# A change to a kernel

A Trainium2 kernel in Tile for eight cores. Each change is traced through the code before it is run; then its result is given, and at the end why.

## The inputs

From the reference program:

~~~python
D_MODEL = 1024
BATCH = 1
SEQ = 2048
DEPTH = 1
SSM_WIDTH = D_MODEL // 2
SSM_GROUP = 16
SSM_GROUPS = SSM_WIDTH // SSM_GROUP
SSM_STATE = 64
ATTN_HEADS = 8
ATTN_HEAD_DIM = 64
ATTN_WIDTH = ATTN_HEADS * ATTN_HEAD_DIM
Q_BLOCK = 128
LN_EPS = 1e-5
DEEPNORM_ALPHA = (2.0 * DEPTH) ** 0.25
DEEPNORM_BETA = (8.0 * DEPTH) ** -0.25
IN_SPLITS = (SSM_WIDTH, SSM_WIDTH, ATTN_WIDTH, ATTN_WIDTH, ATTN_WIDTH, ATTN_HEADS,
             ATTN_WIDTH, D_MODEL, D_MODEL)
IN_COLS = sum(IN_SPLITS)
kernel_name = "hybrid_s5_fox_gated_deepnorm"
~~~

## The kernel

This version passes the check below. Parts that the changes do not touch are left out, as marked.

~~~python
import math
from contextlib import ExitStack
from concourse import bass, mybir
from concourse.masks import make_identity
F32 = mybir.dt.float32
BF = mybir.dt.bfloat16
ACT = mybir.ActivationFunctionType
OP = mybir.AluOpType
AX = mybir.AxisListType
S8 = ("core_a", "core_b", "hbm")
ALPHA = 2.0 ** 0.25
LN_EPS = 1e-5
MAGIC = 12582912.0
NEG = -1.0e30
GROUPS = [list(range(8))]
TWO_PI = 2 * math.pi * (1 - 2e-7)
def input_shard_spec():
    return {
        "w_ada": (None, None, S8),
        "b_ada": (None, S8),
        "lam_re": (None, S8, None),
        "lam_im": (None, S8, None),
# ... lines 23 to 28 left out
    }
def kernel(tc, ins, outs):
    nc = tc.nc
    st = ExitStack()
    with st:
        st.enter_context(nc.allow_non_contiguous_dma("small parameter loads"))
        st.enter_context(nc.allow_low_precision("bf16 compute"))
        st.enter_context(tc.manual_schedule())
        _body(tc, nc, ins, outs[0], st)
def _body(tc, nc, ins, out, st):
    V, A, G, T, SP = nc.vector, nc.scalar, nc.gpsimd, nc.tensor, nc.sync
    cst = st.enter_context(tc.sbuf_pool(name="cst", bufs=1))
    big = st.enter_context(tc.sbuf_pool(name="big", bufs=1))
    tmp = st.enter_context(tc.sbuf_pool(name="tmp", bufs=2))
    psm = st.enter_context(tc.psum_pool(name="psm", bufs=3))
    psx = st.enter_context(tc.psum_pool(name="psx", bufs=2))
    pss = st.enter_context(tc.psum_pool(name="pss", bufs=2))
    pso = st.enter_context(tc.psum_pool(name="pso", bufs=1))
    SZ = {F32: 4, BF: 2}
    cur = [0]
    place = {}
    def bt(name, shape, dt, at=None):
        n = SZ[dt]
        for d in shape[1:]:
            n *= d
        n = (n + 31) // 32 * 32
        if at is None:
            off = cur[0]
            cur[0] += n
        else:
            off = place[at[0]] + at[1]
        place[name] = off
        return big.tile(list(shape), dt, name=name, offset=off)
    def mm(shape=(128, 512), dt=F32):
        return psm.tile(list(shape), dt, name="mm", tag="mm")
    def ct(name, shape, dt=F32):
        return cst.tile(list(shape), dt, name=name)
    def sync_dep(later, earlier):
        tc.add_manual_dep(later.ins, earlier.ins.name,
                          mybir.DependencyInfo(mybir.DependencyClass.Sync, mybir.DependencyReason.DATA), reason="pace")
    modr = bt("modr", [16, 384], F32)
    qkr = bt("qkr", [128, 2, 8, 256], BF)
# ... lines 71 to 74 left out
    x_sb = bt("x_sb", [128, 2, 1024], BF)
    wada = bt("wada", [128, 8, 384], BF)
    wqk = bt("wqk", [128, 8, 1024], BF)
    wxs0 = bt("wxs0", [128, 8, 512], BF)
# ... lines 79 to 81 left out
    wg = bt("wg", [128, 8, 2048], BF)
    zs = bt("zs", [128, 4, 256], BF)
    za = bt("za", [64, 8, 256], BF)
    gt = bt("gt", [128, 16, 256], BF)
    place["dead"] = cur[0]
    cur[0] += 8192
    qks = bt("qks", [64, 2, 8, 256], BF)
    cT = ct("cT", [128, 8], BF)
    SP.dma_start(out=cT[:], in_=ins["c"][0, :].rearrange("(p k) -> p k", k=8))
    wada_v = ins["w_ada"][0, :, :].rearrange("(p k) n -> p k n", k=8)
    A.dma_start(out=wada[:], in_=wada_v)
    bada = ct("bada", [1, 384], BF)
    SP.dma_start(out=bada[:], in_=ins["b_ada"][:, :])
    pid = nc.sync.partition_id()
    for b in range(2):
        SP.dma_start(out=x_sb[:, b, :], in_=ins["x"][0, bass.ds(pid * 128 + b * 1024, 128), :])
    win = ins["w_in"][0].rearrange("(k p) n -> p k n", p=128)
    for i in range(4):
        SP.dma_start(out=wqk[:, 2 * i:2 * i + 2], in_=win[:, 2 * i:2 * i + 2, 1024:2048])
    lr = ct("lr", [128, 4], BF)
    li = ct("li", [128, 4], BF)
    ldt = ct("ldt", [128, 4], BF)
    A.dma_start(out=ldt[:], in_=ins["log_dt"][0, :].partition_broadcast(128))
    for h in range(2):
        A.dma_start(out=lr[h * 64:(h + 1) * 64, :], in_=ins["lam_re"][0, :, :].rearrange("g n -> n g"))
        A.dma_start(out=li[h * 64:(h + 1) * 64, :], in_=ins["lam_im"][0, :, :].rearrange("g n -> n g"))
    bfb = ct("bfb", [128, 8], BF)
    A.dma_start(out=bfb[:], in_=ins["b_f"][0, :].partition_broadcast(128))
    wl = []
    wl.append(SP.dma_start(out=wvf[:, 0:4], in_=win[:, 0:4, 2048:2568]))
    wl.append(SP.dma_start(out=wvf[:, 4:8], in_=win[:, 4:8, 2048:2568]))
    wl.append(SP.dma_start(out=wxs0[:, 0:4], in_=win[:, 0:4, 0:512]))
    wl.append(SP.dma_start(out=wxs0[:, 4:8], in_=win[:, 4:8, 0:512]))
    B1 = ct("B1", [128, 4, 16], BF)
    B2 = ct("B2", [128, 4, 16], BF)
    G.dma_start(out=B1[0:64], in_=ins["ssm_b_re"][0].rearrange("g n h -> n g h"))
    G.dma_start(out=B1[64:128], in_=ins["ssm_b_im"][0].rearrange("g n h -> n g h"))
    G.dma_start(out=B2[0:64], in_=ins["ssm_b_im"][0].rearrange("g n h -> n g h"))
    G.dma_start(out=B2[64:128], in_=ins["ssm_b_re"][0].rearrange("g n h -> n g h"))
    cnat = ct("cnat", [64, 2, 64], BF)
    G.dma_start(out=cnat[:, 0, :], in_=ins["ssm_c_re"][0].rearrange("g h n -> (g h) n"))
    G.dma_start(out=cnat[:, 1, :], in_=ins["ssm_c_im"][0].rearrange("g h n -> (g h) n"))
    d16 = ct("d16", [16, 4], BF)
    G.dma_start(out=d16[:], in_=ins["ssm_d"][0, :].rearrange("(g h) -> h g", g=4))
    def paced(o, i):
        d = SP.dma_start(out=o, in_=i)
        sync_dep(d, wl[-2])
        wl.append(d)
    identf = ct("identf", [128, 128])
    make_identity(nc, identf[:])
    ident = ct("ident", [128, 128], BF)
    G.tensor_copy(ident[:], identf[:])
    onesf = ct("onesf", [128, 128])
    V.memset(onesf[:], 1.0)
    onesb = ct("onesb", [128, 128], BF)
    V.memset(onesb[:], 1.0)
    sel8 = ct("sel8", [16, 8])
    G.affine_select(out=sel8[:], in_=onesf[0:16, 0:8], pattern=[[-2, 8]], compare_op=OP.is_ge, fill=0.0, base=0, channel_multiplier=1)
    G.affine_select(out=sel8[:], in_=sel8[:], pattern=[[2, 8]], compare_op=OP.is_ge, fill=0.0, base=1, channel_multiplier=-1)
    mhalf = ct("mhalf", [128, 2])
    V.memset(mhalf[:], -0.5)
    one0 = ct("one0", [1, 2], BF)
# ... lines 144 to 146 left out
    V.memset(zb[:], 0.0)
    qa = qkr[:, 0].rearrange("p r (b f) -> p b r f", b=2)
    ka = qkr[:, 1].rearrange("p r (b f) -> p b r f", b=2)
    V.memset(qkr[64:128], 0.0)
    V.memset(qkr[64:65, 1], 1.0)
    V.memset(qkr[96:99, 0], 1.0)
    cf = ct("cf", [128, 8])
    A.activation(cf[:], cT[:], ACT.Tanh, scale=0.5)
    V.scalar_tensor_tensor(out=cf[:], in0=cf[:], scalar=1.0, in1=cT[:], op0=OP.add, op1=OP.mult)
    V.tensor_scalar(out=cf[:], in0=cf[:], scalar1=0.5, scalar2=None, op0=OP.mult)
    chl = ct("chl", [128, 8, 2], BF)
    V.tensor_copy(chl[:, :, 0], cf[:])
    V.tensor_tensor(out=chl[:, :, 1], in0=cf[:], in1=chl[:, :, 0], op=OP.subtract)
    pm = mm((2, 384))
    T.matmul(pm[:], lhsT=one0[:], rhs=bada[:], start=True, stop=False)
    for k in range(8):
        T.matmul(pm[:], lhsT=chl[:, k, :], rhs=wada[:, k, :], start=False, stop=(k == 7))
    mods = ct("mods", [2, 384])
    A.copy(mods[:], pm[:])
    shared = [modr[:], qkr[0:64], vr[:], xdr[:], yr[:], orv[0][:]]
    ccx = tc.collective(replica_groups=GROUPS, shared_outs=shared, sems=6)
    cc = ccx.__enter__()
    s_mod, s_qk, s_v, s_x, s_y, s_o = cc.sems
    inc = cc.remote_dma_broadcast_einops(modr[:], mods[:], remote_sem=s_mod, repeat="R p f -> S (R p) f")
    cc.wait_inc(s_mod, inc, acquire=[modr[:]])
    mv = ct("mv", [128, 2, 2])
    bst = ct("bst", [128, 2, 2, 6])
    for b in range(2):
        for c in range(2):
            V.bn_stats(bst[:, b, c, :], x_sb[:, b, c * 512:(c + 1) * 512])
        V.bn_aggr(mv[:, b, :], bst[:, b])
    rstd = ct("rstd", [128, 2])
    V.tensor_scalar(out=rstd[:], in0=mv[:, :, 1], scalar1=LN_EPS, scalar2=None, op0=OP.add)
    G.tensor_tensor(out=rstd[:], in0=rstd[:], in1=mhalf[:], op=OP.pow)
    nmr = ct("nmr", [128, 2])
    V.scalar_tensor_tensor(out=nmr[:], in0=mv[:, :, 0], scalar=-1.0, in1=rstd[:], op0=OP.mult, op1=OP.mult)
    dg = bt("dg", [128, 2, 4, 128], BF, at=("qks", 0))
    for b in range(2):
        for i, sc in enumerate((rstd, nmr)):
            V.tensor_scalar(out=dg[:, b, 2 * i, :], in0=identf[:], scalar1=sc[:, b:b + 1], scalar2=None, op0=OP.mult)
            V.scalar_tensor_tensor(out=dg[:, b, 2 * i + 1, :], in0=identf[:], scalar=sc[:, b:b + 1], in1=dg[:, b, 2 * i, :],
                                   op0=OP.mult, op1=OP.subtract)
    ptr = [mm((128, 2, 256)) for _ in range(3)] + [psx.tile([128, 2, 256], F32, name="px", tag="px")]
    for kp in range(4):
        for i in range(2):
            k = kp * 2 + i
            for b in range(2):
                o = ptr[kp][:, i, b * 128:(b + 1) * 128]
                xb = x_sb[:, b, k * 128:(k + 1) * 128]
                T.matmul(o, lhsT=xb, rhs=dg[:, b, 0, :], start=True, stop=False)
                T.matmul(o, lhsT=xb, rhs=dg[:, b, 1, :], start=False, stop=False)
                T.matmul(o, lhsT=onesb[:], rhs=dg[:, b, 2, :], start=False, stop=False)
                T.matmul(o, lhsT=onesb[:], rhs=dg[:, b, 3, :], start=False, stop=True)
    pst = psx.tile([128, 512], F32, name="px", tag="px")
    pstv = pst[:, 0:24].rearrange("p (b r) -> p b r", b=3)
    for b in range(3):
        T.matmul(pstv[:, b, :], lhsT=modr[:, b * 128:(b + 1) * 128], rhs=sel8[:], start=True, stop=True)
    tl = ct("tl", [128, 24])
    shsc = ct("shsc", [128, 8])
    V.tensor_copy(tl[:].rearrange("p (r b) -> p b r", b=3), pstv)
    V.tensor_scalar(out=shsc[:], in0=tl[:, 8:16], scalar1=1.0, scalar2=None, op0=OP.add)
    uT = bt("uT", [128, 8, 256], BF)
    u32 = bt("u32", [128, 8, 256], F32, at=("gt", 0))
    uL = bt("uL", [128, 8, 256], BF, at=("zs", 0))
    for dst in (uT, u32):
        for k in range(8):
            src = ptr[k // 2][:, k % 2, :]
            if k % 2:
                V.tensor_scalar(out=dst[:, k, :], in0=src, scalar1=shsc[:, k:k + 1], scalar2=tl[:, k:k + 1], op0=OP.mult, op1=OP.add)
            else:
                A.activation(dst[:, k, :], src, ACT.Identity, scale=shsc[:, k:k + 1], bias=tl[:, k:k + 1])
    for kp in range(4):
        G.tensor_tensor(out=uL[:, 2 * kp:2 * kp + 2, :], in0=u32[:, 2 * kp:2 * kp + 2, :], in1=uT[:, 2 * kp:2 * kp + 2, :], op=OP.subtract)
    zf = ct("zf", [128, 128])
    G.memset(zf[:], 0.0)
    mqk = ct("mqk", [128, 128], BF)
    G.affine_select(out=mqk[:], in_=zf[:], pattern=[[-1, 128]], compare_op=OP.is_ge, fill=NEG, base=0, channel_multiplier=1)
    mkq = ct("mkq", [128, 128], BF)
    G.affine_select(out=mkq[:], in_=zf[:], pattern=[[1, 128]], compare_op=OP.is_ge, fill=NEG, base=0, channel_multiplier=-1)
    triu = ct("triu", [128, 128])
    G.affine_select(out=triu[:], in_=onesf[:], pattern=[[1, 128]], compare_op=OP.is_ge, fill=0.0, base=0, channel_multiplier=-1)
    kio = ct("kio", [128, 9])
    G.iota(kio[:], pattern=[[1, 9]], base=0, channel_multiplier=0, allow_small_or_imprecise_dtypes=True)
    cio = ct("cio", [128, 257])
    G.iota(cio[:], pattern=[[1, 257]], base=0, channel_multiplier=0, allow_small_or_imprecise_dtypes=True)
    wxs = bt("wxs", [128, 8, 512], BF, at=("gt", 0))
    def wxs_perm(eng, k0, k1):
        for k in range(k0, k1):
            eng.tensor_copy(wxs[:, k, :].rearrange("p (j h g) -> p j g h", j=8, g=4),
                            wxs0[:, k, :].rearrange("p (j g h) -> p j g h", j=8, g=4))
    tb = {}
    def frac(t, r):
        V.tensor_scalar(out=r, in0=t, scalar1=MAGIC, scalar2=MAGIC, op0=OP.add, op1=OP.subtract)
        V.tensor_tensor(out=t, in0=t, in1=r, op=OP.subtract)
    def tables():
        dt_ = ct("dt_", [128, 4])
        A.activation(dt_[:], ldt[:], ACT.Exp)
        a_ = ct("a_", [128, 4])
        V.tensor_tensor(out=a_[:], in0=lr[:], in1=dt_[:], op=OP.mult)
# ... lines 246 to 250 left out
        V.scalar_tensor_tensor(out=f1[:], in0=li[:], scalar=1.0 / (2 * math.pi), in1=dt_[:], op0=OP.mult, op1=OP.mult)
        frac(f1[:], rnd[:, :, 0])
        V.tensor_tensor(out=ph[:], in0=f1[:].unsqueeze(2).to_broadcast([128, 4, 9]),
                        in1=kio[:].unsqueeze(1).to_broadcast([128, 4, 9]), op=OP.mult)
# ... lines 255 to 257 left out
        V.tensor_scalar(out=em1[:], in0=tn[:], scalar1=-1.0, scalar2=1.0, op0=OP.mult, op1=OP.add)
        V.reciprocal(em1[:], em1[:])
        V.scalar_tensor_tensor(out=em1[:], in0=tn[:], scalar=2.0, in1=em1[:], op0=OP.mult, op1=OP.mult)
        cs = ct("cs", [128, 4, 9])
        V.tensor_scalar(out=cs[:], in0=ph[:], scalar1=0.25, scalar2=None, op0=OP.add)
# ... lines 263 to 271 left out
        V.tensor_scalar(out=cosT[:], in0=sinT[:], scalar1=0.25, scalar2=None, op0=OP.add)
# ... lines 273 to 283 left out
        V.tensor_scalar(out=mg[:, :, 1], in0=em1[:], scalar1=1.0, scalar2=None, op0=OP.add)
        V.tensor_tensor(out=mg[:, :, 2], in0=mg[:, :, 1], in1=mg[:, :, 1], op=OP.mult)
        V.tensor_tensor(out=mg[:, :, 3:5], in0=mg[:, :, 1:3], in1=mg[:, :, 2:3].to_broadcast([128, 4, 2]), op=OP.mult)
        V.tensor_tensor(out=mg[:, :, 5:9], in0=mg[:, :, 1:5], in1=mg[:, :, 4:5].to_broadcast([128, 4, 4]), op=OP.mult)
        den = ct("den", [128, 4])
        t4 = ct("t4", [128, 4])
        V.tensor_tensor(out=den[:], in0=lr[:], in1=lr[:], op=OP.mult)
        V.tensor_tensor(out=t4[:], in0=li[:], in1=li[:], op=OP.mult)
        V.tensor_tensor(out=den[:], in0=den[:], in1=t4[:], op=OP.add)
        V.reciprocal(den[:], den[:])
        yield
        Pr = ct("Pr", [128, 4, 9])
        Pi = ct("Pi", [128, 4, 9])
        V.tensor_tensor(out=Pr[:], in0=mg[:], in1=cs[:], op=OP.mult)
        V.tensor_tensor(out=Pi[:], in0=mg[:], in1=sn[:], op=OP.mult)
        am1 = ct("am1", [128, 4])
        V.tensor_tensor(out=am1[:], in0=em1[:], in1=cs[:, :, 1], op=OP.mult)
        V.scalar_tensor_tensor(out=t4[:], in0=shf[:], scalar=-2.0, in1=shf[:], op0=OP.mult, op1=OP.mult)
        V.tensor_tensor(out=am1[:], in0=am1[:], in1=t4[:], op=OP.add)
        cr = ct("cr", [128, 4])
        ci = ct("ci", [128, 4])
        V.tensor_tensor(out=cr[:], in0=am1[:], in1=lr[:], op=OP.mult)
        V.tensor_tensor(out=t4[:], in0=Pi[:, :, 1], in1=li[:], op=OP.mult)
        V.tensor_tensor(out=cr[:], in0=cr[:], in1=t4[:], op=OP.add)
        V.tensor_tensor(out=cr[:], in0=cr[:], in1=den[:], op=OP.mult)
        V.tensor_tensor(out=ci[:], in0=Pi[:, :, 1], in1=lr[:], op=OP.mult)
        V.tensor_tensor(out=t4[:], in0=am1[:], in1=li[:], op=OP.mult)
        V.tensor_tensor(out=ci[:], in0=ci[:], in1=t4[:], op=OP.subtract)
        V.tensor_tensor(out=ci[:], in0=ci[:], in1=den[:], op=OP.mult)
        yield
        V.tensor_scalar(out=B2[0:64], in0=B2[0:64], scalar1=-1.0, scalar2=None, op0=OP.mult)
        X1 = ct("X1", [128, 4, 16])
        X2 = ct("X2", [128, 4, 16])
# ... lines 317 to 319 left out
        V.tensor_tensor(out=X1[:], in0=B1[:], in1=crb, op=OP.mult)
        V.tensor_tensor(out=X3[:], in0=B2[:], in1=cib, op=OP.mult)
        V.tensor_tensor(out=X1[:], in0=X1[:], in1=X3[:], op=OP.add)
        V.tensor_tensor(out=X2[:], in0=B2[:], in1=crb, op=OP.mult)
        V.tensor_tensor(out=X3[:], in0=B1[:], in1=cib, op=OP.mult)
        V.tensor_tensor(out=X2[:], in0=X2[:], in1=X3[:], op=OP.subtract)
        cn2 = ct("cn2", [64, 2, 128], BF)
        V.tensor_copy(cn2[:, 0, 0:64], cnat[:, 0, :])
        V.tensor_scalar(out=cn2[:, 0, 64:128], in0=cnat[:, 1, :], scalar1=-1.0, scalar2=None, op0=OP.mult)
        V.tensor_copy(cn2[:, 1, 0:64], cn2[:, 0, 64:128])
        V.tensor_scalar(out=cn2[:, 1, 64:128], in0=cnat[:, 0, :], scalar1=-1.0, scalar2=None, op0=OP.mult)
        yield
        pc = psx.tile([128, 2, 64], BF, name="px", tag="px")
# ... lines 333 to 336 left out
        pd = psx.tile([128, 4], F32, name="px", tag="px")
# ... lines 338 to 345 left out
        C2 = C12[:, 1, :].rearrange("p (g h) -> p g h", g=4)
        def bk(t, lo, hi):
            return t[:, :, lo:hi].unsqueeze(3).to_broadcast([128, 4, hi - lo, 16])
        def bh(t):
            return t.unsqueeze(2).to_broadcast([128, 4, 8, 16])
        prd = bt("prd", [128, 4, 8, 16], F32, at=("wada", 0))
        prd2 = bt("prd2", [128, 4, 8, 16], F32, at=("wada", 2048))
        PrR = ct("PrR", [128, 4, 8])
        PiR = ct("PiR", [128, 4, 8])
        for s in range(8):
            V.tensor_copy(PrR[:, :, s], Pr[:, :, 7 - s])
            V.tensor_copy(PiR[:, :, s], Pi[:, :, 7 - s])
        WT = bt("WT", [128, 4, 15, 16], BF)
        V.memset(WT[:], 0.0)
        WTt = bt("WTt", [128, 4, 8, 16], BF)
        yield
        Gm = bt("Gm", [128, 4, 8, 16], BF)
        Gt = bt("Gt", [128, 4, 8, 16], BF)
        for o, a, x, b2, y, op in ((WT[:, :, 0:8, :], bk(PrR, 0, 8), X1[:], bk(PiR, 0, 8), X2[:], OP.add),
                                   (WTt[:], bk(PiR, 0, 8), X1[:], bk(PrR, 0, 8), X2[:], OP.subtract),
                                   (Gm[:], bk(Pr, 1, 9), C1, bk(Pi, 1, 9), C2, OP.add),
                                   (Gt[:], bk(Pr, 1, 9), C2, bk(Pi, 1, 9), C1, OP.subtract)):
            V.tensor_tensor(out=prd[:], in0=a, in1=bh(x), op=OP.mult)
            V.tensor_tensor(out=prd2[:], in0=b2, in1=bh(y), op=OP.mult)
            yield
            V.tensor_tensor(out=o, in0=prd[:], in1=prd2[:], op=op)
            yield
        tb.update(Gm=Gm, Gt=Gt, WT=WT, WTt=WTt)
    def tables2():
        WT, WTt, C12, dsf = tb["WT"], tb["WTt"], tb["C12"], tb["dsf"]
        WE = bt("WE", [128, 4, 2, 128], BF)
        MT = bt("MT", [128, 4, 128], BF)
        for g in range(4):
            pw = psx.tile([128, 2, 128], BF, name="px", tag="px")
            T.transpose(pw[:, 0, :], WT[:, g, 0:8, :].rearrange("p s h -> p (s h)"), ident[:])
            T.transpose(pw[:, 1, :], WTt[:, g].rearrange("p s h -> p (s h)"), ident[:])
            pl = psx.tile([128, 128], F32, name="px", tag="px")
            wflat = WT[:, g].rearrange("p s h -> p (s h)")
            for t in range(8):
                T.matmul(pl[:, t * 16:(t + 1) * 16], lhsT=wflat[:, (7 - t) * 16:(7 - t) * 16 + 128], rhs=C12[:, 0, g * 16:(g + 1) * 16],
                         start=True, stop=True)
            A.copy(WE[:, g], pw[:])
            V.scalar_tensor_tensor(out=MT[:, g, :], in0=identf[:], scalar=dsf[:, g:g + 1], in1=pl[:], op0=OP.mult, op1=OP.add)
            yield
        tb.update(WE=WE, MT=MT)
    vs = bt("vs", [128, 8, 132], BF)
    tg1 = tables()
    def adv(g, n=1):
        for _ in range(n):
            next(g, None)
    adv(tg1)
    for t in range(2):
        for hp in range(2):
            p = mm((128, 2, 256))
            for i in range(2):
                c0 = t * 512 + (hp * 2 + i) * 128
                for k in range(8):
                    T.matmul(p[:, i, :], lhsT=wqk[:, k, c0:c0 + 128], rhs=uT[:, k, :], start=(k == 0), stop=(k == 7))
            dst = qks[:, t, hp * 4:hp * 4 + 4, :].rearrange("p (a b) f -> p b a f", b=2)
            A.activation(dst[:, 0], p[0:64], ACT.Copy, scale=0.125 if t == 0 else 1.0)
            V.tensor_scalar(out=dst[:, 1], in0=p[64:128], scalar1=0.125 if t == 0 else 1.0, scalar2=None, op0=OP.mult)
            adv(tg1)
    inc = cc.remote_dma_broadcast_einops(qkr[0:64], qks[:], remote_sem=s_qk, rearrange="R p t S f -> S p t R f")
    cc.wait_inc(s_qk, inc, acquire=[qkr[0:64]])
    paced(wzs[:, 0:4], win[:, 0:4, 512:1024])
    paced(wzs[:, 4:8], win[:, 4:8, 512:1024])
    fl = ct("fl", [128, 2, 8])
    for b in range(2):
        p = mm()
        pf = mm((128, 8))
        for k in range(8):
            T.matmul(p[:], lhsT=uT[:, k, b * 128:(b + 1) * 128], rhs=wvf[:, k, 0:512], start=(k == 0), stop=(k == 7))
            T.matmul(pf[:], lhsT=uT[:, k, b * 128:(b + 1) * 128], rhs=wvf[:, k, 512:520], start=(k == 0), stop=(k == 7))
        V.tensor_tensor(out=fl[:, b, :], in0=pf[:], in1=bfb[:], op=OP.add)
# ... lines 420 to 423 left out
    V.scalar_tensor_tensor(out=fa[:], in0=fl[:], scalar=-1.0, in1=fl[:], op0=OP.mult, op1=OP.max)
    A.activation(fa[:], fa[:], ACT.Exp, scale=-1.0)
    A.activation(fa[:], fa[:], ACT.Ln, bias=1.0)
    V.scalar_tensor_tensor(out=vs[:].bitcast(F32)[:, :, 64:66].rearrange("p h b -> p b h"), in0=fl[:], scalar=0.0, in1=fa[:],
                           op0=OP.min, op1=OP.subtract)
    inc = cc.remote_dma_broadcast_einops(vr[:], vs[:], remote_sem=s_v, rearrange="R p S f -> S p R f")
    cc.wait_inc(s_v, inc, acquire=[vr[:]])
    xs = bt("xs", [64, 4112], BF)
    xsv = xs[:, 0:4096].rearrange("p (r l f) -> p r l f", r=8, l=2)
    for jp in range(2):
        p = mm()
        for i in range(2):
            j = jp * 2 + i
            for k in range(8):
                T.matmul(p[:, i * 256:(i + 1) * 256], lhsT=wxs[:, k, j * 128:(j + 1) * 128], rhs=uT[:, k, :], start=(k == 0), stop=False)
                T.matmul(p[:, i * 256:(i + 1) * 256], lhsT=wxs[:, k, j * 128:(j + 1) * 128], rhs=uL[:, k, :], start=False, stop=(k == 7))
        for i in range(2):
            j = jp * 2 + i
            pv = p[:, i * 256:(i + 1) * 256].rearrange("p (c s) -> p s c", s=8)
            for h in range(2):
                xo = xsv[:, 2 * j + h].rearrange("p l (s c) -> p l s c", s=8)
                A.copy(xo[:, 0], pv[h * 64:h * 64 + 64])
                V.tensor_tensor(out=xo[:, 1], in0=pv[h * 64:h * 64 + 64], in1=xo[:, 0], op=OP.subtract)
        adv(tg1, 2)
    inc = cc.remote_dma_broadcast_einops(xdr[:], xsv, remote_sem=s_x, rearrange="R p S l f -> S p R l f")
    cc.wait_inc(s_x, inc, acquire=[xdr[:]])
    paced(wza[:, 0:4], win[:, 0:4, 2568:3080])
# ... lines 451 to 473 left out
    def zgroup(w, j0, kind):
# ... lines 475 to 486 left out
        else:
            th = tmp.tile([128, 2, 256], BF, name="th")
# ... lines 489 to 498 left out
    def ssm_a():
        xl = bt("xl", [128, 4, 2, 256], BF, at=("wada", 0))
        xr2 = bt("xr2", [64, 8, 2, 256], BF, at=("xs", 0))
        for l in range(2):
            for b in range(2):
                eng = V if b else G
                eng.tensor_copy(xr2[:, :, l].rearrange("p s (b r c) -> p b r s c", b=2, r=8)[:, b],
                                xdr[:, :, l].rearrange("p r (s b c) -> p b r s c", s=8, b=2)[:, b])
        qs = [A, G]
        for s in range(8):
            qs[s % 2].dma_start(out=xl[s * 16:(s + 1) * 16].rearrange("h g l f -> h g (l f)"), in_=xr2[:, s].rearrange("p l f -> p (l f)"))
        ss["xl"] = xl
    def ssm_b():
# ... lines 512 to 514 left out
        for gp in range(2):
            pe1 = psx.tile([128, 2, 256], F32, name="px", tag="px")
            pe2 = psx.tile([128, 2, 256], F32, name="px", tag="px")
# ... lines 518 to 526 left out
        H = bt("H", [128, 4, 257], F32, at=("xs", 0))
# ... lines 528 to 536 left out
        G.tensor_tensor(out=v1[:], in0=H[:, :, 0:256], in1=cosT[:, :, 0:256], op=OP.mult)
        G.tensor_tensor(out=v2[:], in0=H[:, :, 0:256], in1=sinT[:, :, 0:256], op=OP.mult)
        ss.update(v1=v1, v2=v2)
        yield
    def ssm_c():
# ... lines 542 to 545 left out
        yq = bt("yq", [64, 8, 2, 256], BF, at=("xdr", 0))
        pys = []
        for gp in range(2):
            py = psx.tile([128, 2, 256], F32, name="px", tag="px")
# ... lines 550 to 568 left out
    def ssm_d():
        ydr, yq = ss["ydr"], ss["yq"]
        for l in range(2):
            for b in range(2):
                G.tensor_copy(yq[:, :, l].rearrange("p r (b c t) -> p b r t c", b=2, t=8)[:, b],
                              ydr[:, :, l].rearrange("p t (b r c) -> p b r t c", b=2, r=8)[:, b])
        inc = cc.remote_dma_broadcast_einops(yr[:], yq[:], remote_sem=s_y, rearrange="R p S l f -> S p R l f")
        cc.wait_inc(s_y, inc, acquire=[yr[:]])
        yield
    tl_ = {}
    def gate_fold():
        eighth = bt("eighth", [16, 3, 128], F32, at=("dead", 4096))
        gate = bt("gate", [128, 1024], F32, at=("xs", 0))
        V.tensor_scalar(out=eighth[:], in0=sel8[:, 5:8].unsqueeze(2).to_broadcast([16, 3, 128]), scalar1=0.125, scalar2=None, op0=OP.mult)
        pos = 0
        for r, c0 in ((0, 128), (1, 0), (2, 0)):
            p = psx.tile([128, 512], F32, name="px", tag="px")
            w = 384 - c0
            T.matmul(p[:, 0:w], lhsT=eighth[:, r, :], rhs=modr[:, c0:384], start=True, stop=True)
            A.copy(gate[:, pos:pos + w], p[:, 0:w])
            pos += w
        tl_["gate"] = gate
    def fold(k):
        G.tensor_tensor(out=wo[:, k, :], in0=wo[:, k, :], in1=tl_["gate"][:], op=OP.mult)
    def tail_ssm():
# ... lines 594 to 599 left out
        for j in range(4):
# ... lines 601 to 607 left out
            tg = tmp.tile([128, 256], BF, name="tg")
            A.activation(tg[:], p[:, 1, :], ACT.Tanh, scale=0.5)
            gl = tmp.tile([128, 256], BF, name="gl")
# ... lines 611 to 614 left out
        for jp in range(4):
# ... lines 616 to 626 left out
    V.tensor_scalar(out=ah[:, 0, :], in0=identf[:], scalar1=ALPHA, scalar2=None, op0=OP.mult)
    V.scalar_tensor_tensor(out=ah[:, 1, :], in0=identf[:], scalar=ALPHA, in1=ah[:, 0, :], op0=OP.mult, op1=OP.subtract)
# ... lines 629 to 631 left out
    def tail_attn(b):
# ... lines 633 to 641 left out
        for jq in range(2):
# ... lines 643 to 650 left out
            tq = tmp.tile([128, 4, 128], BF, name="tq")
# ... lines 652 to 668 left out
        V.tensor_scalar(out=rs2[:, b:b + 1], in0=mv2[:, b, 1:2], scalar1=LN_EPS, scalar2=None, op0=OP.add)
        G.tensor_tensor(out=rs2[:, b:b + 1], in0=rs2[:, b:b + 1], in1=mhalf[:, 0:1], op=OP.pow)
# ... lines 671 to 683 left out
    pcs = psx.tile([128, 32], F32, name="px", tag="px")
# ... lines 685 to 690 left out
    V.tensor_tensor_scan(out=pre[:], data0=onesf[:, 0:16], data1=tot[:], initial=0.0, op0=OP.mult, op1=OP.add)
    ncf = ct("ncf", [128, 16])
    V.tensor_tensor(out=ncf[:], in0=tot[:], in1=pre[:], op=OP.subtract)
    V.tensor_tensor(out=ncf[:], in0=ncf[:], in1=pcs[:, 0:16], op=OP.subtract)
# ... lines 695 to 712 left out
    def chain(*gs):
        for g in gs:
            yield from g
    def once(f, *a):
        f(*a)
        yield
    def lazy(f, *a):
        yield from f(*a)
# ... lines 721 to 725 left out
    KA = 99
    oT = bt("oT", [64, 16, 128], BF, at=("qks", 4096))
    def qblk(t, i):
        return t[0:KA, i // 8, i % 8, :]
    def max_units(q):
        mxp = tmp.tile([128, 4, 4], F32, name="mxp")
        V.memset(mxp[:], -3.0e38)
        for b in range(4):
            i = q * 4 + b
            nk = i + 1
            for kc in range((nk + 3) // 4):
                w = min(4, nk - kc * 4)
                ps = psx.tile([128, 512], F32, name="px", tag="px")
# ... lines 739 to 745 left out
        nm = tmp.tile([128, 4], BF, name="nm")
        V.tensor_reduce(out=nm[:], in_=mxp[:], axis=AX.X, op=OP.max, negate=True)
        yield
        pr_ = psx.tile([1, 512], F32, name="px", tag="px")
        for b in range(4):
            T.matmul(pr_[:, b * 128:(b + 1) * 128], lhsT=nm[:, b:b + 1], rhs=ident[:], start=True, stop=True)
        A.copy(qa[64:65, q // 2, (q % 2) * 4:(q % 2) * 4 + 4, :], pr_[:].rearrange("p (r f) -> p r f", r=4))
        yield
    def attn_chunk(q, mx, nmx, fl_, nfl):
        po = pso.tile([128, 4, 65], F32, name="po")
        T.matmul(po[:].rearrange("p a b -> p (a b)"), lhsT=zb[0:1, 0:128], rhs=zb[0:1, 0:260], start=True, stop=False, skip_group_check=True)
        nj = 4 * q + 4
        qv = qa[0:KA, q // 2, (q % 2) * 4:(q % 2) * 4 + 4, :]
        def av(j, pt, off):
            for b in range(off, 4):
                T.matmul(po[:, b, :], lhsT=pt[:, b * 128:(b + 1) * 128], rhs=vaug[:, j, :], start=False,
                         stop=(j == nj - 1), skip_group_check=True)
        prev = None
        for j in range(nj):
            off = max(0, j - 4 * q)
            ps = pss.tile([128, 512], F32, name="ps")
            dgl = j >= 4 * q
            T.matmul(ps[:, off * 128:512], lhsT=qblk(ka, j), rhs=qv[:, off:4, :], start=True, stop=not dgl)
            if dgl:
                T.matmul(ps[:, off * 128:off * 128 + 128], lhsT=ident[:], rhs=mkq[:], start=False, stop=True)
            pt = tmp.tile([128, 512], BF, name="pt")
            A.activation(pt[:, off * 128:512], ps[:, off * 128:512], ACT.Exp)
            if mx is not None:
                adv(mx, nmx)
            adv(fl_, nfl)
            if prev is not None:
                av(*prev)
            prev = (j, pt, off)
        adv(fl_, 1)
        av(*prev)
        if mx is not None:
            adv(mx, 100)
        rc = tmp.tile([128, 4], F32, name="rc")
        V.reciprocal(rc[:], po[:, :, 64])
        on = tmp.tile([128, 4, 64], BF, name="on")
        V.tensor_tensor(out=on[:], in0=po[:, :, 0:64], in1=rc[:].unsqueeze(2).to_broadcast([128, 4, 64]), op=OP.mult)
        adv(fl_, 2)
        pt2 = psx.tile([64, 512], BF, name="px", tag="px")
        for b in range(4):
            T.transpose(pt2[:, b * 128:(b + 1) * 128], on[:, b, :], ident[:])
        V.tensor_copy(oT[:, 4 * q:4 * q + 4, :].rearrange("p r f -> p (r f)"), pt2[:])
# ... lines 792 to 809 left out
    def send_fin(b, sem):
        inc = cc2.remote_dma_broadcast_einops(outr[b][:], tl_["fin%d" % b][:], remote_sem=sem, repeat="R p f -> S p R f")
        cc2.wait_inc(sem, inc, acquire=[outr[b][:]])
        ov = out[0, b * 1024:(b + 1) * 1024, :].rearrange("(r p) f -> p r f", p=128)
        for i in range(2):
            (SP if i else A).dma_start(out=ov[:, 4 * i:4 * i + 4], in_=outr[b][:, 4 * i:4 * i + 4])
# ... lines 816 to 827 left out
~~~

## The check

Each version is built for the chip and then run in the instruction-level simulator with its race detector on. The run must end, and the outputs must be finite and agree with the reference within bounds. A version can fail by a data race, a semaphore race, a deadlock, NaN or inf, wrong values, a read of memory that it has not written, or a refusal by the build. The simulator fills memory that was never written with NaN and refuses most reads of bytes that still belong to an earlier tile. Tile gives a tile its slot at its first write; tiles of one tag take their slots in the order in which the code first writes them, while other ready work may be reordered; a deadlock over slots is found when the kernel is built. The race detector takes semaphore waits and drains, with what follows from them, as order. Queue order serves between TensorE's matmuls and transposes, except in the row-tile case below; on another engine it does not order a compute instruction's write after an earlier compute instruction's read, whatever the distance. It also counts as data races, when nothing orders them, two engines on one PSUM bank and 32-partition quadrant, reads included; two matmuls from different row tiles of one tiling mode into one bank and quadrant; and two Pool instructions in which different Q7 cores both read or both write the same 16 partitions, the cores being counted from each operand's start partition. A wait on an engine's compute instruction covers its earlier compute instructions. Most reads of SBUF or PSUM bytes last written under another tensor's name are refused, padding included.

## Change 1, to the kernel above

~~~diff
--- before.py
+++ after.py
@@ -84,29 +84,34 @@
     za = bt("za", [64, 8, 256], BF)
     gt = bt("gt", [128, 16, 256], BF)
     place["dead"] = cur[0]
-    cur[0] += 8192
+    cur[0] += 8224
     qks = bt("qks", [64, 2, 8, 256], BF)
     cT = ct("cT", [128, 8], BF)
     SP.dma_start(out=cT[:], in_=ins["c"][0, :].rearrange("(p k) -> p k", k=8))
     wada_v = ins["w_ada"][0, :, :].rearrange("(p k) n -> p k n", k=8)
     A.dma_start(out=wada[:], in_=wada_v)
-    bada = ct("bada", [1, 384], BF)
-    SP.dma_start(out=bada[:], in_=ins["b_ada"][:, :])
+    onesb = ct("onesb", [128, 128], BF)
+    V.memset(onesb[:], 1.0)
+    warm = ct("warm", [1, 2])
+    V.memset(warm[:], 0.0)
+    A.activation(warm[:], warm[:], ACT.Tanh)
+    lr = ct("lr", [128, 4], BF)
+    li = ct("li", [128, 4], BF)
+    ldt = ct("ldt", [128, 4], BF)
+    G.dma_start(out=ldt[:], in_=ins["log_dt"][0, :].partition_broadcast(128))
+    for h in range(2):
+        G.dma_start(out=lr[h * 64:(h + 1) * 64, :], in_=ins["lam_re"][0, :, :].rearrange("g n -> n g"))
+        G.dma_start(out=li[h * 64:(h + 1) * 64, :], in_=ins["lam_im"][0, :, :].rearrange("g n -> n g"))
     pid = nc.sync.partition_id()
     for b in range(2):
         SP.dma_start(out=x_sb[:, b, :], in_=ins["x"][0, bass.ds(pid * 128 + b * 1024, 128), :])
+    bada = ct("bada", [1, 384], BF)
+    SP.dma_start(out=bada[:], in_=ins["b_ada"][:, :])
     win = ins["w_in"][0].rearrange("(k p) n -> p k n", p=128)
     for i in range(4):
         SP.dma_start(out=wqk[:, 2 * i:2 * i + 2], in_=win[:, 2 * i:2 * i + 2, 1024:2048])
-    lr = ct("lr", [128, 4], BF)
-    li = ct("li", [128, 4], BF)
-    ldt = ct("ldt", [128, 4], BF)
-    A.dma_start(out=ldt[:], in_=ins["log_dt"][0, :].partition_broadcast(128))
-    for h in range(2):
-        A.dma_start(out=lr[h * 64:(h + 1) * 64, :], in_=ins["lam_re"][0, :, :].rearrange("g n -> n g"))
-        A.dma_start(out=li[h * 64:(h + 1) * 64, :], in_=ins["lam_im"][0, :, :].rearrange("g n -> n g"))
     bfb = ct("bfb", [128, 8], BF)
-    A.dma_start(out=bfb[:], in_=ins["b_f"][0, :].partition_broadcast(128))
+    SP.dma_start(out=bfb[:], in_=ins["b_f"][0, :].partition_broadcast(128))
     wl = []
     wl.append(SP.dma_start(out=wvf[:, 0:4], in_=win[:, 0:4, 2048:2568]))
     wl.append(SP.dma_start(out=wvf[:, 4:8], in_=win[:, 4:8, 2048:2568]))
@@ -114,15 +119,16 @@
     wl.append(SP.dma_start(out=wxs0[:, 4:8], in_=win[:, 4:8, 0:512]))
     B1 = ct("B1", [128, 4, 16], BF)
     B2 = ct("B2", [128, 4, 16], BF)
-    G.dma_start(out=B1[0:64], in_=ins["ssm_b_re"][0].rearrange("g n h -> n g h"))
-    G.dma_start(out=B1[64:128], in_=ins["ssm_b_im"][0].rearrange("g n h -> n g h"))
-    G.dma_start(out=B2[0:64], in_=ins["ssm_b_im"][0].rearrange("g n h -> n g h"))
-    G.dma_start(out=B2[64:128], in_=ins["ssm_b_re"][0].rearrange("g n h -> n g h"))
     cnat = ct("cnat", [64, 2, 64], BF)
-    G.dma_start(out=cnat[:, 0, :], in_=ins["ssm_c_re"][0].rearrange("g h n -> (g h) n"))
-    G.dma_start(out=cnat[:, 1, :], in_=ins["ssm_c_im"][0].rearrange("g h n -> (g h) n"))
     d16 = ct("d16", [16, 4], BF)
-    G.dma_start(out=d16[:], in_=ins["ssm_d"][0, :].rearrange("(g h) -> h g", g=4))
+    def param_loads():
+        G.dma_start(out=B1[0:64], in_=ins["ssm_b_re"][0].rearrange("g n h -> n g h"))
+        G.dma_start(out=B1[64:128], in_=ins["ssm_b_im"][0].rearrange("g n h -> n g h"))
+        G.dma_start(out=B2[0:64], in_=ins["ssm_b_im"][0].rearrange("g n h -> n g h"))
+        G.dma_start(out=B2[64:128], in_=ins["ssm_b_re"][0].rearrange("g n h -> n g h"))
+        G.dma_start(out=cnat[:, 0, :], in_=ins["ssm_c_re"][0].rearrange("g h n -> (g h) n"))
+        G.dma_start(out=cnat[:, 1, :], in_=ins["ssm_c_im"][0].rearrange("g h n -> (g h) n"))
+        G.dma_start(out=d16[:], in_=ins["ssm_d"][0, :].rearrange("(g h) -> h g", g=4))
     def paced(o, i):
         d = SP.dma_start(out=o, in_=i)
         sync_dep(d, wl[-2])
@@ -133,8 +139,6 @@
     G.tensor_copy(ident[:], identf[:])
     onesf = ct("onesf", [128, 128])
     V.memset(onesf[:], 1.0)
-    onesb = ct("onesb", [128, 128], BF)
-    V.memset(onesb[:], 1.0)
     sel8 = ct("sel8", [16, 8])
     G.affine_select(out=sel8[:], in_=onesf[0:16, 0:8], pattern=[[-2, 8]], compare_op=OP.is_ge, fill=0.0, base=0, channel_multiplier=1)
     G.affine_select(out=sel8[:], in_=sel8[:], pattern=[[2, 8]], compare_op=OP.is_ge, fill=0.0, base=1, channel_multiplier=-1)
@@ -147,9 +151,16 @@
     V.memset(zb[:], 0.0)
     qa = qkr[:, 0].rearrange("p r (b f) -> p b r f", b=2)
     ka = qkr[:, 1].rearrange("p r (b f) -> p b r f", b=2)
+    kio = ct("kio", [128, 9])
+    G.iota(kio[:], pattern=[[1, 9]], base=0, channel_multiplier=0, allow_small_or_imprecise_dtypes=True)
+    cio = ct("cio", [128, 257])
+    G.iota(cio[:], pattern=[[1, 257]], base=0, channel_multiplier=0, allow_small_or_imprecise_dtypes=True)
     V.memset(qkr[64:128], 0.0)
-    V.memset(qkr[64:65, 1], 1.0)
-    V.memset(qkr[96:99, 0], 1.0)
+    def dummies(n):
+        dmy = pso.tile([128, 260], F32, name="po", tag="po")
+        for _ in range(n):
+            T.matmul(dmy[:, 0:128], lhsT=onesb[:], rhs=onesb[:], start=True, stop=True)
+    dummies(44)
     cf = ct("cf", [128, 8])
     A.activation(cf[:], cT[:], ACT.Tanh, scale=0.5)
     V.scalar_tensor_tensor(out=cf[:], in0=cf[:], scalar=1.0, in1=cT[:], op0=OP.add, op1=OP.mult)
@@ -158,9 +169,10 @@
     V.tensor_copy(chl[:, :, 0], cf[:])
     V.tensor_tensor(out=chl[:, :, 1], in0=cf[:], in1=chl[:, :, 0], op=OP.subtract)
     pm = mm((2, 384))
-    T.matmul(pm[:], lhsT=one0[:], rhs=bada[:], start=True, stop=False)
     for k in range(8):
-        T.matmul(pm[:], lhsT=chl[:, k, :], rhs=wada[:, k, :], start=False, stop=(k == 7))
+        T.matmul(pm[:], lhsT=chl[:, k, :], rhs=wada[:, k, :], start=(k == 0), stop=False)
+    T.matmul(pm[:], lhsT=one0[:], rhs=bada[:], start=False, stop=True)
+    dummies(36)
     mods = ct("mods", [2, 384])
     A.copy(mods[:], pm[:])
     shared = [modr[:], qkr[0:64], vr[:], xdr[:], yr[:], orv[0][:]]
@@ -169,54 +181,6 @@
     s_mod, s_qk, s_v, s_x, s_y, s_o = cc.sems
     inc = cc.remote_dma_broadcast_einops(modr[:], mods[:], remote_sem=s_mod, repeat="R p f -> S (R p) f")
     cc.wait_inc(s_mod, inc, acquire=[modr[:]])
-    mv = ct("mv", [128, 2, 2])
-    bst = ct("bst", [128, 2, 2, 6])
-    for b in range(2):
-        for c in range(2):
-            V.bn_stats(bst[:, b, c, :], x_sb[:, b, c * 512:(c + 1) * 512])
-        V.bn_aggr(mv[:, b, :], bst[:, b])
-    rstd = ct("rstd", [128, 2])
-    V.tensor_scalar(out=rstd[:], in0=mv[:, :, 1], scalar1=LN_EPS, scalar2=None, op0=OP.add)
-    G.tensor_tensor(out=rstd[:], in0=rstd[:], in1=mhalf[:], op=OP.pow)
-    nmr = ct("nmr", [128, 2])
-    V.scalar_tensor_tensor(out=nmr[:], in0=mv[:, :, 0], scalar=-1.0, in1=rstd[:], op0=OP.mult, op1=OP.mult)
-    dg = bt("dg", [128, 2, 4, 128], BF, at=("qks", 0))
-    for b in range(2):
-        for i, sc in enumerate((rstd, nmr)):
-            V.tensor_scalar(out=dg[:, b, 2 * i, :], in0=identf[:], scalar1=sc[:, b:b + 1], scalar2=None, op0=OP.mult)
-            V.scalar_tensor_tensor(out=dg[:, b, 2 * i + 1, :], in0=identf[:], scalar=sc[:, b:b + 1], in1=dg[:, b, 2 * i, :],
-                                   op0=OP.mult, op1=OP.subtract)
-    ptr = [mm((128, 2, 256)) for _ in range(3)] + [psx.tile([128, 2, 256], F32, name="px", tag="px")]
-    for kp in range(4):
-        for i in range(2):
-            k = kp * 2 + i
-            for b in range(2):
-                o = ptr[kp][:, i, b * 128:(b + 1) * 128]
-                xb = x_sb[:, b, k * 128:(k + 1) * 128]
-                T.matmul(o, lhsT=xb, rhs=dg[:, b, 0, :], start=True, stop=False)
-                T.matmul(o, lhsT=xb, rhs=dg[:, b, 1, :], start=False, stop=False)
-                T.matmul(o, lhsT=onesb[:], rhs=dg[:, b, 2, :], start=False, stop=False)
-                T.matmul(o, lhsT=onesb[:], rhs=dg[:, b, 3, :], start=False, stop=True)
-    pst = psx.tile([128, 512], F32, name="px", tag="px")
-    pstv = pst[:, 0:24].rearrange("p (b r) -> p b r", b=3)
-    for b in range(3):
-        T.matmul(pstv[:, b, :], lhsT=modr[:, b * 128:(b + 1) * 128], rhs=sel8[:], start=True, stop=True)
-    tl = ct("tl", [128, 24])
-    shsc = ct("shsc", [128, 8])
-    V.tensor_copy(tl[:].rearrange("p (r b) -> p b r", b=3), pstv)
-    V.tensor_scalar(out=shsc[:], in0=tl[:, 8:16], scalar1=1.0, scalar2=None, op0=OP.add)
-    uT = bt("uT", [128, 8, 256], BF)
-    u32 = bt("u32", [128, 8, 256], F32, at=("gt", 0))
-    uL = bt("uL", [128, 8, 256], BF, at=("zs", 0))
-    for dst in (uT, u32):
-        for k in range(8):
-            src = ptr[k // 2][:, k % 2, :]
-            if k % 2:
-                V.tensor_scalar(out=dst[:, k, :], in0=src, scalar1=shsc[:, k:k + 1], scalar2=tl[:, k:k + 1], op0=OP.mult, op1=OP.add)
-            else:
-                A.activation(dst[:, k, :], src, ACT.Identity, scale=shsc[:, k:k + 1], bias=tl[:, k:k + 1])
-    for kp in range(4):
-        G.tensor_tensor(out=uL[:, 2 * kp:2 * kp + 2, :], in0=u32[:, 2 * kp:2 * kp + 2, :], in1=uT[:, 2 * kp:2 * kp + 2, :], op=OP.subtract)
     zf = ct("zf", [128, 128])
     G.memset(zf[:], 0.0)
     mqk = ct("mqk", [128, 128], BF)
@@ -225,15 +189,7 @@
     G.affine_select(out=mkq[:], in_=zf[:], pattern=[[1, 128]], compare_op=OP.is_ge, fill=NEG, base=0, channel_multiplier=-1)
     triu = ct("triu", [128, 128])
     G.affine_select(out=triu[:], in_=onesf[:], pattern=[[1, 128]], compare_op=OP.is_ge, fill=0.0, base=0, channel_multiplier=-1)
-    kio = ct("kio", [128, 9])
-    G.iota(kio[:], pattern=[[1, 9]], base=0, channel_multiplier=0, allow_small_or_imprecise_dtypes=True)
-    cio = ct("cio", [128, 257])
-    G.iota(cio[:], pattern=[[1, 257]], base=0, channel_multiplier=0, allow_small_or_imprecise_dtypes=True)
-    wxs = bt("wxs", [128, 8, 512], BF, at=("gt", 0))
-    def wxs_perm(eng, k0, k1):
-        for k in range(k0, k1):
-            eng.tensor_copy(wxs[:, k, :].rearrange("p (j h g) -> p j g h", j=8, g=4),
-                            wxs0[:, k, :].rearrange("p (j g h) -> p j g h", j=8, g=4))
+    G.memset(qkr[64:65, 1], 1.0)
     tb = {}
     def frac(t, r):
         V.tensor_scalar(out=r, in0=t, scalar1=MAGIC, scalar2=MAGIC, op0=OP.add, op1=OP.subtract)
@@ -353,22 +309,25 @@
         PrR = ct("PrR", [128, 4, 8])
         PiR = ct("PiR", [128, 4, 8])
         for s in range(8):
-            V.tensor_copy(PrR[:, :, s], Pr[:, :, 7 - s])
-            V.tensor_copy(PiR[:, :, s], Pi[:, :, 7 - s])
+            G.tensor_copy(PrR[:, :, s], Pr[:, :, 7 - s])
+            G.tensor_copy(PiR[:, :, s], Pi[:, :, 7 - s])
         WT = bt("WT", [128, 4, 15, 16], BF)
         V.memset(WT[:], 0.0)
         WTt = bt("WTt", [128, 4, 8, 16], BF)
         yield
+        X1v = X1[:]
+        prdP = bt("prdP", [128, 4, 8, 16], F32, at=("dead", 4128))
+        prdP2 = bt("prdP2", [128, 4, 8, 16], F32, at=("dead", 4128 + 2048))
         Gm = bt("Gm", [128, 4, 8, 16], BF)
         Gt = bt("Gt", [128, 4, 8, 16], BF)
-        for o, a, x, b2, y, op in ((WT[:, :, 0:8, :], bk(PrR, 0, 8), X1[:], bk(PiR, 0, 8), X2[:], OP.add),
-                                   (WTt[:], bk(PiR, 0, 8), X1[:], bk(PrR, 0, 8), X2[:], OP.subtract),
+        for o, a, x, b2, y, op in ((WT[:, :, 0:8, :], bk(PrR, 0, 8), X1v, bk(PiR, 0, 8), X2[:], OP.add),
+                                   (WTt[:], bk(PiR, 0, 8), X1v, bk(PrR, 0, 8), X2[:], OP.subtract),
                                    (Gm[:], bk(Pr, 1, 9), C1, bk(Pi, 1, 9), C2, OP.add),
                                    (Gt[:], bk(Pr, 1, 9), C2, bk(Pi, 1, 9), C1, OP.subtract)):
-            V.tensor_tensor(out=prd[:], in0=a, in1=bh(x), op=OP.mult)
-            V.tensor_tensor(out=prd2[:], in0=b2, in1=bh(y), op=OP.mult)
-            yield
-            V.tensor_tensor(out=o, in0=prd[:], in1=prd2[:], op=op)
+            eng, q1, q2 = (V, prd, prd2) if x is X1v else (G, prdP, prdP2)
+            eng.tensor_tensor(out=q1[:], in0=a, in1=bh(x), op=OP.mult)
+            eng.tensor_tensor(out=q2[:], in0=b2, in1=bh(y), op=OP.mult)
+            eng.tensor_tensor(out=o, in0=q1[:], in1=q2[:], op=op)
             yield
         tb.update(Gm=Gm, Gt=Gt, WT=WT, WTt=WTt)
     def tables2():
@@ -388,12 +347,75 @@
             V.scalar_tensor_tensor(out=MT[:, g, :], in0=identf[:], scalar=dsf[:, g:g + 1], in1=pl[:], op0=OP.mult, op1=OP.add)
             yield
         tb.update(WE=WE, MT=MT)
-    vs = bt("vs", [128, 8, 132], BF)
     tg1 = tables()
     def adv(g, n=1):
         for _ in range(n):
             next(g, None)
-    adv(tg1)
+    adv(tg1, 2)
+    mv = ct("mv", [128, 2, 2])
+    bst = ct("bst", [128, 2, 2, 6])
+    for b in range(2):
+        for c in range(2):
+            V.bn_stats(bst[:, b, c, :], x_sb[:, b, c * 512:(c + 1) * 512])
+        V.bn_aggr(mv[:, b, :], bst[:, b])
+    rstd = ct("rstd", [128, 2])
+    V.tensor_scalar(out=rstd[:], in0=mv[:, :, 1], scalar1=LN_EPS, scalar2=None, op0=OP.add)
+    G.tensor_tensor(out=rstd[:], in0=rstd[:], in1=mhalf[:], op=OP.pow)
+    nmr = ct("nmr", [128, 2])
+    V.scalar_tensor_tensor(out=nmr[:], in0=mv[:, :, 0], scalar=-1.0, in1=rstd[:], op0=OP.mult, op1=OP.mult)
+    nmhl = ct("nmhl", [128, 2, 2], BF)
+    V.tensor_copy(nmhl[:, :, 0], nmr[:])
+    V.tensor_tensor(out=nmhl[:, :, 1], in0=nmr[:], in1=nmhl[:, :, 0], op=OP.subtract)
+    pnm = psx.tile([2, 256], F32, name="px", tag="px")
+    for b in range(2):
+        T.matmul(pnm[:, b * 128:(b + 1) * 128], lhsT=nmhl[:, b, :], rhs=ident[:], start=True, stop=True)
+    nmrow = bt("nmrow", [2, 256], BF, at=("qks", 1024))
+    A.copy(nmrow[:], pnm[:])
+    dg = bt("dg", [128, 2, 2, 128], BF, at=("qks", 0))
+    for b in range(2):
+        V.tensor_scalar(out=dg[:, b, 0, :], in0=identf[:], scalar1=rstd[:, b:b + 1], scalar2=None, op0=OP.mult)
+        V.scalar_tensor_tensor(out=dg[:, b, 1, :], in0=identf[:], scalar=rstd[:, b:b + 1], in1=dg[:, b, 0, :],
+                               op0=OP.mult, op1=OP.subtract)
+    ptr = [mm((128, 2, 256)) for _ in range(3)] + [psx.tile([128, 2, 256], F32, name="px", tag="px")]
+    for kp in range(4):
+        for i in range(2):
+            k = kp * 2 + i
+            for b in range(2):
+                o = ptr[kp][:, i, b * 128:(b + 1) * 128]
+                xb = x_sb[:, b, k * 128:(k + 1) * 128]
+                T.matmul(o, lhsT=onesb[0:2, :], rhs=nmrow[:, b * 128:(b + 1) * 128], start=True, stop=False)
+                T.matmul(o, lhsT=xb, rhs=dg[:, b, 0, :], start=False, stop=False)
+                T.matmul(o, lhsT=xb, rhs=dg[:, b, 1, :], start=False, stop=True)
+    adv(tg1, 1)
+    pst = psx.tile([128, 512], F32, name="px", tag="px")
+    pstv = pst[:, 0:24].rearrange("p (b r) -> p b r", b=3)
+    for b in range(3):
+        T.matmul(pstv[:, b, :], lhsT=modr[:, b * 128:(b + 1) * 128], rhs=sel8[:], start=True, stop=True)
+    tl = ct("tl", [128, 24])
+    shsc = ct("shsc", [128, 8])
+    V.tensor_copy(tl[:].rearrange("p (r b) -> p b r", b=3), pstv)
+    V.tensor_scalar(out=shsc[:], in0=tl[:, 8:16], scalar1=1.0, scalar2=None, op0=OP.add)
+    uT = bt("uT", [128, 8, 256], BF)
+    u32 = bt("u32", [128, 8, 256], F32, at=("gt", 0))
+    uL = bt("uL", [128, 8, 256], BF, at=("zs", 0))
+    for dst in (uT, u32):
+        for k in range(8):
+            src = ptr[k // 2][:, k % 2, :]
+            if (k // 2) % 2:
+                V.tensor_scalar(out=dst[:, k, :], in0=src, scalar1=shsc[:, k:k + 1], scalar2=tl[:, k:k + 1], op0=OP.mult, op1=OP.add)
+            else:
+                A.activation(dst[:, k, :], src, ACT.Identity, scale=shsc[:, k:k + 1], bias=tl[:, k:k + 1])
+    for kp in range(4):
+        G.tensor_tensor(out=uL[:, 2 * kp:2 * kp + 2, :], in0=u32[:, 2 * kp:2 * kp + 2, :], in1=uT[:, 2 * kp:2 * kp + 2, :], op=OP.subtract)
+    G.memset(qkr[96:99, 0], 1.0)
+    param_loads()
+    wxs = bt("wxs", [128, 8, 512], BF, at=("gt", 0))
+    def wxs_perm(eng, k0, k1):
+        for k in range(k0, k1):
+            eng.tensor_copy(wxs[:, k, :].rearrange("p (j h g) -> p j g h", j=8, g=4),
+                            wxs0[:, k, :].rearrange("p (j g h) -> p j g h", j=8, g=4))
+    vs = bt("vs", [128, 8, 132], BF)
+    adv(tg1, 1)
     for t in range(2):
         for hp in range(2):
             p = mm((128, 2, 256))
@@ -403,12 +425,12 @@
                     T.matmul(p[:, i, :], lhsT=wqk[:, k, c0:c0 + 128], rhs=uT[:, k, :], start=(k == 0), stop=(k == 7))
             dst = qks[:, t, hp * 4:hp * 4 + 4, :].rearrange("p (a b) f -> p b a f", b=2)
             A.activation(dst[:, 0], p[0:64], ACT.Copy, scale=0.125 if t == 0 else 1.0)
-            V.tensor_scalar(out=dst[:, 1], in0=p[64:128], scalar1=0.125 if t == 0 else 1.0, scalar2=None, op0=OP.mult)
-            adv(tg1)
+            A.activation(dst[:, 1], p[64:128], ACT.Copy, scale=0.125 if t == 0 else 1.0)
     inc = cc.remote_dma_broadcast_einops(qkr[0:64], qks[:], remote_sem=s_qk, rearrange="R p t S f -> S p t R f")
     cc.wait_inc(s_qk, inc, acquire=[qkr[0:64]])
     paced(wzs[:, 0:4], win[:, 0:4, 512:1024])
     paced(wzs[:, 4:8], win[:, 4:8, 512:1024])
+    adv(tg1, 4)
     fl = ct("fl", [128, 2, 8])
     for b in range(2):
         p = mm()
@@ -437,13 +459,14 @@
             for k in range(8):
                 T.matmul(p[:, i * 256:(i + 1) * 256], lhsT=wxs[:, k, j * 128:(j + 1) * 128], rhs=uT[:, k, :], start=(k == 0), stop=False)
                 T.matmul(p[:, i * 256:(i + 1) * 256], lhsT=wxs[:, k, j * 128:(j + 1) * 128], rhs=uL[:, k, :], start=False, stop=(k == 7))
-        for i in range(2):
-            j = jp * 2 + i
-            pv = p[:, i * 256:(i + 1) * 256].rearrange("p (c s) -> p s c", s=8)
-            for h in range(2):
-                xo = xsv[:, 2 * j + h].rearrange("p l (s c) -> p l s c", s=8)
-                A.copy(xo[:, 0], pv[h * 64:h * 64 + 64])
-                V.tensor_tensor(out=xo[:, 1], in0=pv[h * 64:h * 64 + 64], in1=xo[:, 0], op=OP.subtract)
+        x32 = bt("x32_%d" % jp, [128, 2, 256], F32, at=("dead", 2048 * jp))
+        pv = p[:].rearrange("p (i c s) -> p i s c", i=2, s=8)
+        A.copy(x32[:].rearrange("p i (s c) -> p i s c", s=8), pv)
+        xo = xsv[:, 4 * jp:4 * jp + 4].rearrange("p (i h) l f -> p h i l f", h=2)
+        for h in range(2):
+            A.copy(xo[:, h, :, 0, :].rearrange("p i (s c) -> p i s c", s=8), pv[h * 64:h * 64 + 64])
+        for h in range(2):
+            V.tensor_tensor(out=xo[:, h, :, 1, :], in0=x32[h * 64:h * 64 + 64], in1=xo[:, h, :, 0, :], op=OP.subtract)
         adv(tg1, 2)
     inc = cc.remote_dma_broadcast_einops(xdr[:], xsv, remote_sem=s_x, rearrange="R p S l f -> S p R l f")
     cc.wait_inc(s_x, inc, acquire=[xdr[:]])
@@ -570,7 +593,7 @@
         ydr, yq = ss["ydr"], ss["yq"]
         for l in range(2):
             for b in range(2):
-                G.tensor_copy(yq[:, :, l].rearrange("p r (b c t) -> p b r t c", b=2, t=8)[:, b],
+                (V.tensor_copy if b else A.copy)(yq[:, :, l].rearrange("p r (b c t) -> p b r t c", b=2, t=8)[:, b],
                               ydr[:, :, l].rearrange("p t (b r c) -> p b r t c", b=2, r=8)[:, b])
         inc = cc.remote_dma_broadcast_einops(yr[:], yq[:], remote_sem=s_y, rearrange="R p S l f -> S p R l f")
         cc.wait_inc(s_y, inc, acquire=[yr[:]])
@@ -578,7 +601,7 @@
     tl_ = {}
     def gate_fold():
         eighth = bt("eighth", [16, 3, 128], F32, at=("dead", 4096))
-        gate = bt("gate", [128, 1024], F32, at=("xs", 0))
+        gate = bt("gate", [128, 1024], F32, at=("wada", 0))
         V.tensor_scalar(out=eighth[:], in0=sel8[:, 5:8].unsqueeze(2).to_broadcast([16, 3, 128]), scalar1=0.125, scalar2=None, op0=OP.mult)
         pos = 0
         for r, c0 in ((0, 128), (1, 0), (2, 0)):
@@ -752,7 +775,7 @@
         A.copy(qa[64:65, q // 2, (q % 2) * 4:(q % 2) * 4 + 4, :], pr_[:].rearrange("p (r f) -> p r f", r=4))
         yield
     def attn_chunk(q, mx, nmx, fl_, nfl):
-        po = pso.tile([128, 4, 65], F32, name="po")
+        po = pso.tile([128, 4, 65], F32, name="po", tag="po")
         T.matmul(po[:].rearrange("p a b -> p (a b)"), lhsT=zb[0:1, 0:128], rhs=zb[0:1, 0:260], start=True, stop=False, skip_group_check=True)
         nj = 4 * q + 4
         qv = qa[0:KA, q // 2, (q % 2) * 4:(q % 2) * 4 + 4, :]
~~~

### Trace

1. Hunks in order.
- "dead" grows from 8192 to 8224 bytes. `onesb` moves up and `warm` is new. `ldt/lr/li` loads go to the Pool queue, `bada` moves after `x_sb`, `bfb` goes to SP.
- The B1/B2/cnat/d16 loads are wrapped in `param_loads()`.
- `kio`, `cio` move up. The two ones-memsets of `qkr` leave Vector. `dummies` writes the `pso` tag "po".
- `pm`: the bias matmul goes last.
- LN, transposes and uT move after the `tables` definition. `G.memset(qkr[64:65, 1], 1.0)` and later `G.memset(qkr[96:99, 0], 1.0)` appear.
- `tables`: PrR/PiR copies and the Gm/Gt products go to Pool, with `prdP`, `prdP2` in "dead". One yield per product is dropped.
- LN: `nmhl`, `pnm` (psx), `nmrow`, and a smaller `dg`.
- qk: the second half is evacuated by ScalarE. The adv counts change.
- xs: `x32_0/1` in "dead", with wider copies and subtracts.
- `ssm_d`: copies go to Vector and ScalarE. `gate` moves to "wada". `po` gets a tag.

2. Space. `prdP` holds 4·8·16·4 = 2048 bytes at 4128..6176, and `prdP2` is at 6176..8224, which is exactly the new size. `x32_0` holds 2·256·4 = 2048 bytes at 0, and `x32_1` at 2048..4096. `eighth` is at 4096..5632 over `prdP`, but it is written whole by `V.tensor_scalar(out=eighth[:]` before its matmuls read it. The growth is 32 bytes plus a few tiny tiles.

3. Do the dummies block `pso`, which has one buffer? The first `dmy` is written 44 times and never read. The second and then `po` take the slot in code order, and nothing later touches an older `dmy`. The tile is 260·4 = 1040 bytes, within one bank. `onesb` is memset before. Closed by `V.memset(onesb[:], 1.0)`.

4. `pm`: at k=0 start is true, k=1..7 accumulate, and the bias ends with `stop=True`. The first matmul clears the bits and covers the same 2×384 output. This closes.

5. LN algebra. `pnm[:, b*128:...]` has lhsT [128,2] and rhs ident [128,128], giving [2,128]: row 0 the high part, row 1 the low part, both exact in bf16. `nmrow` is 512 bytes at qks+1024, and `dg` is 2·2·128·2 = 1024 bytes at 0, so they do not overlap. For kp=0, i=0, b=0, the K=2 matmul of `onesb[0:2, :]` with `nmrow` sums high and low over all 128 output partitions, then two K=128 matmuls add. Its start clears the bits of the earlier finished slices of the bank, whose data remain. At kp=3, i=1, b=1 the same holds. psx has two slots: `pnm` is read by `A.copy` before its slot is reused, `ptr[3]` takes one, `pst` one. This closes.

6. Are B1, B2 and cnat loaded before use? Advances before `param_loads()` are 2 and 1. The printed segments of `tables` end after `V.reciprocal(den[:], den[:])`, after `ci`, and after `cn2`. By those yields alone, the third advance would read B2 ahead of its load. `tables` is partly left out (246 to 250, 255 to 257, 263 to 271, 273 to 283), so the number of yields is unknown. One hidden yield would put the B2 segment on the `adv(tg1, 1)` after the loads. It remains a possible G, undecided.

7. Gm/Gt on Pool: `x is X1v` is true for the first two tuples and false for C1, C2. C12 is in SBUF, as it serves as a matmul operand. The operands are [128,4,8,16] from partition 0. `PrR` on Pool reads Pr from Vector, a cross-engine dependency that Tile tracks. Legal.

8. Pool memsets at nonzero starts. `G.memset(qkr[64:65, 1], 1.0)` starts at partition 64, so counting from the operand's start, core 0 writes the group 64..79. The Pool compute before it writes `triu` over 128 partitions, where core 4 writes 64..79. Different tiles create no data dependency. The memset's data dependency is on `V.memset(qkr[64:128], 0.0)`, which does not wait for `triu`. The Trainium skill's GPSIMD page says consecutive Pool instructions are no barrier between cores. The same holds for `qkr[96:99, 0]` (core 0) after the last `uL` subtract (core 6 for 96..111). This meets the check's Pool clause unless a wait is placed for it; a likely data race, found at simulation.

9. xs evacuation, jp=0. `pv` is [128, i=2, s=8, c=32] and x32_0 receives it whole. `xo` takes r = 2i+h for jp=0 and 4+2i+h for jp=1, matching the old `2 * j + h`. The values are right. The subtract reads `in0=x32[h * 64:h * 64 + 64]` and `in1=xo[:, h, :, 0, :]`. For h=0 both start at partition 0. For h=1 in0 starts at partition 64 and in1 at partition 0, both SBUF. Before the change in0 was `pv`, in PSUM, so only one SBUF input existed.
Is that allowed? The Trainium skill's VectorE page states that the compiler back end compares the start partitions of the SBUF inputs of `tensor_tensor` and refuses the instruction with NCC_IBIR297 when they differ. Here they differ, 64 against 0, at both jp=0 and jp=1. Tile orders later Vector instructions behind such a pair to prevent the hang, but that does not alter the operands which the back end compares.

10. `ssm_d`: Vector and ScalarE copy 64 partitions from `ydr`, disjoint in b. ScalarE and Vector may write SBUF. `gate` is 4096 bytes at wada, within 6144, over `xl`; its writes are three copies of 256, 384 and 384 columns = 1024, covering it. The reads of `xl` are in `ssm_b` and `ssm_c`, both partly left out, and the order is not printed.

11. qk: ScalarE reads `p[64:128]` from PSUM and writes partitions 0..63, with a single tensor input. This closes.

12. Weighing. The fault met earliest is step 9's: it lies in a static operand pair and the build comes before any simulation. Step 8's Pool conflict follows if the build lets it through, and step 6 depends on unseen yields. The forecast is a refusal by the build over the h=1 subtract.

Verdict before the run: the build refuses it (chance of passing: 20 in 100).

### Result

The version passed the check.

## Why change 1 passed

A near version was refused by the build:

~~~text
AssertionError: offset=143056 for "prdP" in pool "big" must be at least 0 and a multiple of 32, the tile's alignment
~~~

From that version to this one (the hunks that bear on the fault; 3 others are left out):

~~~diff
--- before.py
+++ after.py
@@ -317,6 +317,6 @@
         yield
         X1v = X1[:]
-        prdP = bt("prdP", [128, 4, 8, 16], F32, at=("dead", 4112))
-        prdP2 = bt("prdP2", [128, 4, 8, 16], F32, at=("dead", 4112 + 2048))
+        prdP = bt("prdP", [128, 4, 8, 16], F32, at=("dead", 4128))
+        prdP2 = bt("prdP2", [128, 4, 8, 16], F32, at=("dead", 4128 + 2048))
         Gm = bt("Gm", [128, 4, 8, 16], BF)
         Gt = bt("Gt", [128, 4, 8, 16], BF)
~~~

The near version's message names `prdP`: offset 143056 in pool "big" is not a multiple of 32. The rule comes from the message. In that version `prdP` lay at `("dead", 4112)`, so "dead" begins at 143056 − 4112 = 138944 = 4342 · 32. The base is aligned because `bt` rounds every tile it appends with `(n + 31) // 32 * 32`. The remainder came from 4112 = 128 · 32 + 16.

In this version 4128 = 129 · 32 puts `prdP` at 143072, and `4128 + 2048` keeps `prdP2` aligned. `prdP2` ends at 4128 + 4096 = 8224, exactly what `cur[0] += 8224` reserves; the old 8192 would have let its last 32 bytes run into `qks`. The two `x32` tiles fill 0 to 4096, below `prdP`. `eighth` overlaps `prdP` but is written whole before its matmuls read it.

The h=1 subtract, with `x32[64:128]` beside `xo` at partition 0, was accepted by this build and ran in the simulator. The VectorE page says the compiler back end refuses such a pair with NCC_IBIR297, but that refusal was not raised in this check. Tile makes the later Vector instructions that could hang with such a pair wait for it. How a chip run goes: not run.

The trace in hindsight. Step 9 went wrong. It read the pair's partitions correctly, 64 against 0, but took the VectorE page's refusal as part of this check's build without a printed line showing that. It had itself noted that Tile orders later Vector instructions behind such a pair.

Step 8's forecast of a data race did not come true either. `G.memset(qkr[64:65, 1], 1.0)` and the `triu` select write different tensors. The check's Pool clause goes by cores and partitions, not by tensors, so that alone does not clear the pair; the printed code does not show why the detector reported nothing. The earlier writer of those `qkr` bytes is `V.memset(qkr[64:128], 0.0)`, another engine on the same tile, which Tile orders.

Step 6's suspicion is settled by the pass: a B2 read ahead of its load would have been refused as unwritten memory.

Step 2 summed the "dead" region correctly but never tested the new offsets for alignment. `bt` rounding to 32 and 4128 = 129 · 32 would have closed that.

To carry over. When tiles are placed at hand-written offsets in a shared region, check that base plus offset is a multiple of the tile's alignment (32 here) as well as that the last tile ends inside the reservation. Two Pool writes to different tensors can still fall under this check's Pool clause, so compare cores and partitions and look for a wait between them.
